# A change to a kernel

A Trainium2 kernel in raw Bass. Each change is traced through the code before it is run; then its result is given, and at the end why.

## The inputs

From the reference program:

~~~python
D_MODEL = 1024
BATCH = 1
SEQ = 256
DEPTH = 2
N_MIXERS = 4
ALPHA = (2 * DEPTH) ** 0.25
BETA = (8 * DEPTH) ** -0.25
LN_EPS = 1e-5
ML_HEADS = 4
ML_DV = D_MODEL // ML_HEADS
ML_DK = ML_DV // 2
ML_CHUNK = 64
ML_IN = 2 * ML_HEADS * ML_DK + 2 * D_MODEL + 4 * ML_HEADS
GLA_HEADS = 4
GLA_DK = D_MODEL // 2 // GLA_HEADS
GLA_DV = D_MODEL // GLA_HEADS
GLA_RANK = 16
GLA_TAU = 16.0
GLA_CHUNK = 32
GLA_IN = 2 * GLA_HEADS * GLA_DK + 2 * D_MODEL + 2 * GLA_RANK
LRU_WIDTH = D_MODEL
LRU_BLOCKS = 4
LRU_BW = LRU_WIDTH // LRU_BLOCKS
CONV_WIDTH = 4
LRU_C = 8.0
LRU_IN = 2 * LRU_WIDTH
MLA_HEADS = 8
MLA_NOPE = 128
MLA_ROPE = 64
MLA_DV = 128
MLA_Q_RANK = 384
MLA_KV_RANK = 256
MLA_IN = MLA_Q_RANK + MLA_KV_RANK + MLA_ROPE
ROPE_THETA = 10000.0
Q_BLOCK = 128
N_EXPERTS = 16
EXPERT_FF = 1024
CAPACITY_FACTOR = 2
N_MLSTM = (DEPTH - 0 + N_MIXERS - 1) // N_MIXERS
N_GLA = (DEPTH - 1 + N_MIXERS - 1) // N_MIXERS
N_LRU = (DEPTH - 2 + N_MIXERS - 1) // N_MIXERS
DEPTH_2 = 1
def setup_inputs(seed=0):
    out = dict(first_inputs(seed))
    for name, value in second_inputs(seed + 1).items():
        if name != "x":
            out[name + "_2"] = value
    return out
def setup_inputs(seed=0):
    import zlib
    import numpy as np
    out = dict(_drawn_inputs(seed))
    spreads = {}
    factors = {'mlstm_norm_g': 8.0,
     'gla_gate_b': 5.401,
     'gla_norm_g': 8.0,
     'attn_norm_2': 7.44,
     'ffn_norm_2': 3.907,
     'conv_b_2': 3.917,
     'final_norm_2': 2.865}
    for name, (base, spread) in spreads.items():
        noise = np.random.default_rng([zlib.crc32(name.encode()), seed]).standard_normal(out[name].shape)
        drawn = base * np.exp(spread * noise) if base else spread * noise
        out[name] = __import__('jax').numpy.asarray(drawn.astype(out[name].dtype))
    for name, factor in factors.items():
        out[name] = (out[name] * factor).astype(out[name].dtype)
    return out
~~~

## The kernel

This version passes the check below. Parts that the changes do not touch are left out, as marked.

~~~python
import math
from contextlib import ExitStack
import numpy as np
import concourse.bass as bass
from concourse import mybir
ALU = mybir.AluOpType
ACT = mybir.ActivationFunctionType
AX = mybir.AxisListType
F32 = mybir.dt.float32
U8 = mybir.dt.uint8
P = 128
S = 256
TT = S // P
D = 1024
KC = D // P
DEPTH = 2
ALPHA = (2 * DEPTH) ** 0.25
LN_EPS = 1e-5
RMS_EPS = 1e-6
BIG = 1e30
H = 4
DK = 128
DV = 256
VW = DV + 1
GLA_TAU = 16.0
RANK = 16
E = 16
CAP = 2 * S // E
EG = P // CAP
NG = E // EG
AH = 16
AD = 64
BUCKETS = 32
MAXDIST = 128
FF = 2816
FB = FF // P
UPT = FF // S
SLOTS = 8
TILE = 4096
TPE = 6
T_MLSTM = 0
T_MOE = [8, 112]
T_GLA = 104
T_QKV = 208
T_WO = 214
T_UP = 216
T_DOWN = T_UP + UPT
N_DOWN = (FB + 3) // 4
LEVELS = [64, 32, 16, 8, 4, 2, 1]
WROW = 3 * P
def constants():
    i = np.arange(P)
    ident = np.eye(P, dtype=np.float32)
    flip = ident[::-1].copy()
    after = np.where(i[:, None] > i[None, :], BIG, 0).astype(np.float32)
    before = np.where(i[:, None] < i[None, :], BIG, 0).astype(np.float32)
    slots = np.tile(np.arange(1, CAP + 1, dtype=np.float32), (P, 1))
    n = np.arange(DEPTH * E)
    logit_of = (i[:, None] % (DEPTH * E) == n[None, :]).astype(np.float32)
    main = np.concatenate([ident, flip, after, before, slots, logit_of], 1)
    n = np.arange(64)
    masks = np.zeros((P, 2, len(LEVELS), 64), np.float32)
# ... lines 63 to 67 left out
    dist = np.arange(S)[::-1]
    half = BUCKETS // 2
    nf = np.maximum(dist, 1).astype(np.float32)
    large = half + (np.log(nf / np.float32(half)) / np.float32(math.log(MAXDIST / half))
                    * np.float32(BUCKETS - half)).astype(np.int32)
    bucket = np.where(dist < half, dist, np.minimum(large, BUCKETS - 1))
    onehot = (np.arange(BUCKETS)[:, None] == bucket[None, :]).astype(np.float32)
    return main, masks.reshape(P, -1), onehot
def build(nc, t, out):
    with ExitStack() as ctx:
        build_in(nc, t, out, ctx)
def build_in(nc, t, out, ctx):
    def sem(name):
        return ctx.enter_context(nc.semaphore(name))
    def sbuf(name, cols, dt=F32):
        return ctx.enter_context(nc.sbuf_tensor(name, [P, cols], dt))
    ring = sbuf("weight_ring", SLOTS * TILE)
    consts = sbuf("consts", 4 * P + CAP + DEPTH * E)
    ident = consts[:, 0:P]
    flip = consts[:, P:2 * P]
    mask_after = consts[:, 2 * P:3 * P]
    mask_before = consts[:, 3 * P:4 * P]
    slot_ids = consts[:, 4 * P:4 * P + CAP]
    logit_of = consts[:, 4 * P + CAP:4 * P + CAP + DEPTH * E]
    ones = sbuf("ones", 8)
    ln_eps, rms_eps = ones[:, 1:2], ones[:, 2:3]
    router_t = sbuf("router", DEPTH * KC * E)
    level_masks = sbuf("level_masks", 2 * len(LEVELS) * 64, U8)
    x_tok_t = sbuf("x_tok", TT * D)
    xT_t = sbuf("xT", KC * S)
    acc_t = sbuf("acc", TT * D)
# ... lines 99 to 102 left out
    room = sbuf("phase_room", 9600)
    x_tok = x_tok_t[:, :].rearrange("p (t d) -> p t d", t=TT)
    acc = acc_t[:, :].rearrange("p (t d) -> p t d", t=TT)
    xT = xT_t[:, :].rearrange("p (k s) -> p k s", k=KC)
    gain_row = gb_t[:, 0:D]
    bias_row = gb_t[:, D:2 * D]
    def rooms(*sizes):
        at, got = 0, []
        for n in sizes:
            got.append(room[:, at:at + n])
            at += n
        assert at <= 9600, at
        return got
# ... lines 116 to 137 left out
    b_t = mix_t[:, 0:2 * H * S]
    b_cum = b_t.rearrange("p (n s) -> p n s", s=S)
    q_dec = mix_t[:, 2048:3072].rearrange("p (d n) -> p d n", d=2)
    wglr = wglr_t[:, :].rearrange("p (k n) -> p k n", k=KC)
    k_dec = acc_t[:, :].rearrange("p (d n) -> p d n", d=2)
    diffs = gate[:, :, 512:1024]
    gate_w_sb = room[0:2 * RANK, 7840:8864].rearrange("p (d n) -> p d n", d=2)
    gate_b_rows = room[0:8, 8864:8992]
    glrT = room[0:2 * RANK, 8992:9248]
    attn_row = room[:, 7840:8864]
    gate_b_cols = small[:, 80:88]
    A = gb_t[:, :].rearrange("p (s h t) -> p s h t", s=TT, h=H)
    (xin_t, sel_t, selg_t, turned_t, hid, silu_g, exp_t, aff_t,
     affT_t, work_t, picked_t, part_t) = rooms(
        1024, 1024, S, 2 * S, S, S, 1024, 32, 256, 256, 256, S)
    xinT = xin_t.rearrange("p (k n) -> p k n", k=KC)
    sel = sel_t.rearrange("p (t n) -> p t n", t=TT)
    selg = selg_t.rearrange("p (t n) -> p t n", t=TT)
    hidT = turned_t[:, 0:S].rearrange("p (c n) -> p c n", c=2)
    selT = turned_t[:, S:2 * S]
    w_router = router_t[:, :].rearrange("p (k l n) -> p k l n", l=DEPTH, k=KC)
    aff = aff_t.rearrange("p (t e) -> p t e", t=TT)
    top8 = small[0:E, 160:192]
    row_max_r = small[:, 136:138]
    row_sum_r = small[:, 138:140]
    inv_sum_r = small[:, 140:142]
    aqk_t, av_t, prob_t, probT_t = rooms(16 * S, TT * D, 768, 768)
    aqk = aqk_t.rearrange("p (n s) -> p n s", s=S)
    av = av_t.rearrange("p (t d) -> p t d", t=TT)
    probs = prob_t.rearrange("p (b n) -> p b n", b=2)
    probsT = probT_t.rearrange("p (b n) -> p b n", b=2)
    bias_flip = acc_t[:, :].rearrange("p (b h n) -> p b h n", b=2, h=4)
    neg_max = small[:, 144:148]
    prob_sum = small[:, 148:152]
    inv_prob = small[:, 152:156]
    rel_T = room[0:BUCKETS, 8900:8916]
    dist_hot = room[0:BUCKETS, 8400:8400 + S]
# ... lines 175 to 182 left out
    PS = [ctx.enter_context(nc.psum_tensor(f"bank{i}", [P, 512], F32)) for i in range(8)]
    bias_dram = nc.dram_tensor("bias_rows_dram", (AH, WROW), F32, kind="Internal")
    landed = [sem(f"landed{i}") for i in range(SLOTS)]
    tile_used = sem("tile_used")
    ident_landed = sem("ident_landed")
# ... lines 188 to 208 left out
    dve_seq, act_seq = sem("dve_seq"), sem("act_seq")
# ... lines 210 to 228 left out
    prod_done = sem("prod_done")
    placed = sem("placed")
    diag_done, diag_placed = sem("diag_done"), sem("diag_placed")
    gla_out = sem("gla_out")
    logits_part, logits_copied = sem("logits_part"), sem("logits_copied")
    logits_done = sem("logits_done")
    router_max, aff_exp, aff_ready = (
        sem("router_max"), sem("aff_exp"), sem("aff_ready"))
    affT_done = sem("affT_done")
    slots_ready, slotsT_done = sem("slots_ready"), sem("slotsT_done")
    sel_ready = sem("sel_ready")
    alpha_x = sem("alpha_x")
    xin_done, xin_act, xin_dve = (
        sem("xin_done"), sem("xin_act"), sem("xin_dve"))
    selg_ready = sem("selg_ready")
    turned_copied = sem("turned_copied")
    exp_act, exp_dve = sem("exp_act"), sem("exp_dve")
    silu_done = sem("silu_done")
    hid_done = sem("hid_done")
    turned = sem("turned")
    comb_done = sem("comb_done")
    relb_done, relb_copied, relb_stored = sem("relb_done"), sem("relb_copied"), sem("relb_stored")
    bias_landed = [sem("bias_landed0"), sem("bias_landed1")]
    s_done, max_done, probs_exp, p_ready = sem("s_done"), sem("max_done"), sem("probs_exp"), sem("p_ready")
    pt_done, pt_copied, o_done, o_copied = sem("pt_done"), sem("pt_copied"), sem("o_done"), sem("o_copied")
    convT_done, convT_copied = sem("convT_done"), sem("convT_copied")
    taps_done, conv_done, ff_silu, ff_ready = sem("taps_done"), sem("conv_done"), sem("ff_silu"), sem("ff_ready")
    out_landed = sem("out_landed")
    def slot(n):
        s = n % SLOTS
        return ring[:, s * TILE:(s + 1) * TILE]
    def arrived(pe, n, more=0):
        pe.wait_ge(landed[n % SLOTS], 16 * (n // SLOTS + 1) + more)
    class Chain:
        def __init__(self, eng, s):
            self.eng, self.s, self.n = eng, s, 0
        def link(self, ins):
            self.n += 1
            ins.then_inc(self.s, 1)
            self.eng.wait_ge(self.s, self.n)
    U_X0, U_Y0, U_M0, U_X1, U_Y1, U_M1, U_ATT, U_FFN, U_OUT = range(9)
    def tokens_count(use, tt):
        if use == U_ATT:
            return TT * (use - 1) + 2 * (tt + 1)
        return TT * (use - 1 + (use >= U_ATT)) + tt + 1
    def taken(stage, i):
        return (0, 4, 6)[stage] + i + 1
    def pieces_before(layer):
        return 4 * layer
    HEAD_NORMS, LAYER_NORMS, RMS_NORMS = (0, 3), (1, 2, 4, 5), (6, 7, 8)
    def root_count(n, tt):
        if n in (LAYER_NORMS[3], RMS_NORMS[0]):
            return TT * LAYER_NORMS[3] + 2 * tt + (1 if n == LAYER_NORMS[3] else 2)
        return TT * n + tt + 1
    def var_count(n, tt):
        return TT * n + tt + 1
    block = ctx.enter_context(nc.Block())
    @block.sync
    def _(sp):
        def free(n):
            if n >= SLOTS:
                sp.wait_ge(tile_used, n - SLOTS + 1)
        def load(n, src, dst=None):
            free(n)
            sp.dma_start(slot(n) if dst is None else dst, src).then_inc(landed[n % SLOTS], 16)
        def columns(n, w, first, count):
            v = w.rearrange("(k p) n -> p k n", p=P)
            for j in range(count):
                load(n + j, v[:, :, first + 512 * j:first + 512 * (j + 1)],
                     slot(n + j).rearrange("p (k n) -> p k n", k=KC))
        def experts(layer):
            ws = [t[w][layer].rearrange("e (r k p) n -> e r p k n", p=P, k=4)
                  for w in ("moe_w_gate", "moe_w_up", "moe_w_down")]
            base = T_MOE[layer]
            with sp.Fori(0, NG) as g:
                for j in range(EG):
                    for c in range(TPE):
                        n = TPE * j + c
                        sp.wait_ge(tile_used, g * (EG * TPE) + (base + n - SLOTS + 1))
                        sp.dma_start(slot(n).rearrange("p (k n) -> p k n", k=4),
                                     ws[c // 2][bass.ds(g * EG + j, 1), c % 2].rearrange("e p k n -> p (e k) n")
                                     ).then_inc(landed[n % SLOTS], 16)
        for tt in range(TT):
            sp.dma_start(x_tok[:, tt], t["x"][0, tt * P:(tt + 1) * P]).then_inc(x_landed[tt], 16)
            if tt == 0:
                sp.dma_start(ident, t["const_main"][:, 0:P]).then_inc(ident_landed, 16)
        w_in = t["mlstm_w_in"][0].rearrange("(k p) n -> p k n", p=P)
        for c, s_ in ((0, first_half_landed), (S, landed[0])):
            sp.dma_start(slot(0).rearrange("p (k n) -> p k n", k=KC)[:, :, c:c + S], w_in[:, :, c:c + S]
                         ).then_inc(s_, 16)
        columns(T_MLSTM + 1, t["mlstm_w_in"][0], 512, 1)
        sp.dma_start(wgate, w_in[:, :, 3072:3088]).then_inc(small_landed[0], 16)
        sp.dma_start(gate_bias, t["mlstm_gate_b"][0].rearrange("a b (c o) -> (a b c) o", o=1)
                     ).then_inc(small_landed[0], 16)
        sp.dma_start(rel_T, t["rel_bias_2"].rearrange("h b -> b h"), allow_slow_non_contiguous=True
                     ).then_inc(small_landed[1], 16)
        sp.dma_start(dist_hot, t["const_onehot"]).then_inc(small_landed[1], 16)
        sp.dma_start(consts[:, P:], t["const_main"][:, P:]).then_inc(const_landed, 16)
        columns(T_MLSTM + 2, t["mlstm_w_in"][0], 1024, 4)
        columns(T_MLSTM + 6, t["mlstm_w_out"][0], 0, 2)
# ... lines 329 to 339 left out
        for i in range(UPT):
            n = T_UP + i
            free(n)
            dst = slot(n).rearrange("p (k h n) -> p k h n", k=KC, h=2)
            for h in range(2):
                sp.dma_start(dst[:, :, h, :], up[:, :, h, S * i:S * (i + 1)]).then_inc(landed[n % SLOTS], 16)
        down = t["w_down_2"][0].rearrange("(k p) n -> p k n", p=P)
        for i in range(N_DOWN):
            n = T_DOWN + i
            k = min(4, FB - 4 * i)
            load(n, down[:, 4 * i:4 * i + k, :], slot(n)[:, 0:k * D].rearrange("p (k n) -> p k n", k=k))
    def up_landed(n):
        twice = sum(1 for m in range(T_UP, min(n + 1, T_DOWN)) if m % SLOTS == n % SLOTS)
        return 16 * (n // SLOTS + 1 + twice)
    @block.gpsimd
    def _(pool):
        def row(dst, src, s):
            pool.dma_start(dst, src.partition_broadcast(P)).then_inc(s, 16)
        def norm_rows(g, b):
            row(gain_row, g, rows_landed)
            row(bias_row, b, rows_landed)
# ... lines 361 to 364 left out
        nc.gpsimd.memset(bias_rows[:, S:WROW], -BIG).then_inc(ones_ready, 1)
        pool.wait_ge(landed[0], 16)
        masks_f32 = acc_t[:, 0:2 * len(LEVELS) * 64]
        pool.dma_start(masks_f32, t["const_masks"]).then_inc(small_landed[2], 16)
        row(ng_t[:, :], t["mlstm_norm_g"][0], gain_landed)
        for layer in range(DEPTH):
# ... lines 371 to 379 left out
        def output_gate(layer, part):
            pool.wait_ge(piece_out, pieces_before(layer) + (4 if layer else 0) + 2 + part)
            pool.wait_ge(gain_landed, 16 * (layer + 1))
            c = slice(512 * min(part, 1), 512 * min(part, 1) + 512)
            for i in (range(TT) if part == 0 else (part - 1,)):
                last = nc.gpsimd.tensor_tensor(gate[:, i, c], gate[:, i, c], ng_t[:, c], ALU.mult)
            last.then_inc(gate_ready, 1)
        def moe_small(layer, u_moe):
            pool.wait_ge(tokens_ready, tokens_count(u_moe, TT - 1))
            for i in range(TT):
                last = nc.gpsimd.tensor_scalar(acc[:, i], x_tok[:, i], ALPHA, 0.0, ALU.mult, ALU.add)
            last.then_inc(alpha_x, 1)
            norm_rows(t["ln_g"][layer, 1], t["ln_b"][layer, 1])
# ... lines 393 to 436 left out
        for g in range(AH // 4):
            if g >= 2:
                pool.wait_ge(s_done, 4 * (g - 1))
            src = bass.AP(bias_dram, 4 * g * WROW, [[1, P], [WROW, 4], [1, S]])
            pool.dma_start(bias_flip[:, g % 2], src).then_inc(bias_landed[g % 2], 16)
        for tt in range(TT):
            pool.wait_ge(tokens_ready, tokens_count(U_OUT, tt))
# ... lines 444 to 446 left out
    def _(pe):
        mm = nc.tensor.matmul
        turn = nc.tensor.transpose
        def turn_tile(src, use, i):
            if use == U_X0:
                pe.wait_ge(x_landed[i], 16)
# ... lines 453 to 460 left out
            if i == 1:
                pe.wait_ge(tr_dve, use + 1)
        def transposes(src, use):
            for i in range(TT):
                turn_tile(src, use, i)
# ... lines 466 to 488 left out
        def piece(layer, n, p, bank, chunks=range(KC)):
# ... lines 490 to 595 left out
        def gla():
            turn_tile(x_tok, U_X1, 0)
            piece(1, T_GLA, 0, PS[0])
            turn_tile(x_tok, U_X1, 1)
            pe.wait_ge(small_landed[5], 16)
            for k in range(KC):
# ... lines 602 to 606 left out
            pe.wait_ge(small_landed[3], 48)
            turn(PS[5][:, 0:8], gate_b_rows, ident[0:8, 0:8]).then_inc(glr_done, 1)
            pe.wait_ge(glr_copied, 2)
            for n in range(2 * H):
# ... lines 611 to 625 left out
            for i in range(2 * (len(LEVELS) + 1)):
                d = i % 2
                if d == 0:
                    n, half = 4 + i // 4, (i // 2) % 2
                    if n >= 6 and half == 0:
                        pe.wait_ge(piece_out, pieces_before(1) + n - 1)
                    piece(1, T_GLA + 4 + (n - 4) // 2, n, PS[2 + n % 2], range(4 * half, 4 * half + 4))
                pe.wait_ge(scaled_done, i + 1)
                if i >= 2:
# ... lines 635 to 654 left out
        def moe(layer, use):
            transposes(x_tok, use)
            pe.wait_ge(router_landed, 16 * DEPTH)
            for k in range(KC):
# ... lines 659 to 665 left out
                last = mm(PS[1][:, tt * E:(tt + 1) * E], part_t[:, tt * P:(tt + 1) * P],
                          logit_of[:, layer * E:(layer + 1) * E], start=True, stop=True)
            last.then_inc(logits_done, 1)
            pe.wait_ge(aff_ready, layer + 1)
            for tt in range(TT):
                last = turn(PS[2][0:E, tt * P:(tt + 1) * P], aff[:, tt, :], ident)
            last.then_inc(affT_done, 1)
            pe.wait_ge(alpha_x, layer + 1)
            for tt in range(TT):
                for i in range(2):
                    mm(PS[4 + 2 * tt + i][:, :], ident, acc[:, tt, i * 512:(i + 1) * 512],
                       start=True, stop=True, skip_group_check=True)
            pe.wait_ge(slots_ready, layer + 1)
            for tt in range(TT):
                last = turn(PS[3][:, tt * E:(tt + 1) * E], picked_t[0:E, tt * P:(tt + 1) * P], ident[0:E, 0:E])
            last.then_inc(slotsT_done, 1)
            pe.wait_ge(sel_ready, 2 * layer + 1)
            base, n0, m0 = T_MOE[layer], E * layer, NG * layer
            with pe.Fori(0, NG) as g:
                def gather(half):
                    for k in range(4 * half, 4 * half + 4):
                        for tt in range(TT):
                            last = mm(PS[half][:, (k % 4) * P:(k % 4 + 1) * P], x_tok[:, tt, k * P:(k + 1) * P],
                                      sel[:, tt, bass.ts(g, P)], start=(tt == 0), stop=(tt == TT - 1))
                    last.then_inc(xin_done, 1)
                gather(0)
                for j in range(EG):
                    def tile(c):
                        n = TPE * j + c
                        pe.wait_ge(landed[n % SLOTS], g * (16 * EG * TPE // SLOTS)
                                   + 16 * ((base + n) // SLOTS + 1))
                        return slot(n).rearrange("p (k n) -> p k n", k=4)
                    def up_products(c, r, bank):
                        w = tile(c + r)
                        for k in range(4):
                            for q in range(4):
                                last = mm(bank[q * CAP:(q + 1) * CAP, 0:S],
                                          xinT[:, 4 * r + k, j * CAP:(j + 1) * CAP],
                                          w[:, k, q * S:(q + 1) * S],
                                          start=(r == 0 and k == 0), stop=(r == 1 and k == 3),
                                          skip_group_check=True)
                        last.then_inc(tile_used, 1)
                    if j == 0:
                        pe.wait_ge(xin_act, g + (m0 + 1))
                    pe.wait_ge(silu_done, g * EG + (n0 + j + 1))
                    up_products(0, 0, PS[2])
                    if j == 0:
                        gather(1)
                        pe.wait_ge(xin_dve, g + (m0 + 1))
                    up_products(0, 1, PS[2])
                    pe.wait_ge(hid_done, g * EG + (n0 + j + 1))
                    for r in range(2):
                        up_products(2, r, PS[3])
                    pe.wait_ge(selg_ready, g * EG + (n0 + j + 1))
                    pe.wait_ge(silu_done, g * EG + (n0 + j + 2))
                    for tt in range(TT):
                        turn(PS[2][:, S + tt * P:S + (tt + 1) * P], selg[:, tt], ident)
                    pe.wait_ge(hid_done, g * EG + (n0 + j + 2))
                    for c in range(2):
                        last = turn(PS[2][:, c * P:(c + 1) * P], hid[:, c * P:(c + 1) * P], ident)
                    last.then_inc(turned, 1)
                    pe.wait_ge(turned_copied, g * EG + (n0 + j + 1))
                    for r in range(2):
                        w = tile(4 + r)
                        for i in range(2):
                            for k in range(4):
                                kk = 4 * r + k
                                last = mm(PS[i][k * CAP:(k + 1) * CAP, :],
                                          hidT[:, kk % 2, (kk // 2) * CAP:(kk // 2 + 1) * CAP],
                                          w[:, k, i * 512:(i + 1) * 512],
                                          start=(r == 0), stop=(r == 1), skip_group_check=True)
                        last.then_inc(tile_used, 1)
                    pe.wait_ge(exp_act, g * EG + (n0 + j + 1))
                    pe.wait_ge(exp_dve, g * EG + (n0 + j + 1))
                    for tt in range(TT):
                        for i in range(2):
                            last = mm(PS[4 + 2 * tt + i][:, :], selT[:, tt * P:(tt + 1) * P],
                                      exp_t[:, i * 512:(i + 1) * 512], start=False, stop=True,
                                      skip_group_check=True)
                        last.then_inc(comb_done, 1)
        def attention():
            for tt in range(TT):
                turn_tile(acc, U_ATT, tt)
                if tt == 0:
                    arrived(pe, T_QKV)
                w = slot(T_QKV).rearrange("p (k n) -> p k n", k=KC)
                for k in range(KC):
                    last = mm(PS[4 + tt][:, :], xT[:, k, tt * P:(tt + 1) * P], w[:, k, :],
                              start=(k == 0), stop=(k == KC - 1))
            last.then_inc(tile_used, 1)
            for i in range(1, 6):
# ... lines 757 to 773 left out
            def turn_probs(h):
                pe.wait_ge(p_ready, h + 1)
                if h >= 2:
                    pe.wait_ge(pt_copied, h - 1)
                b, pr = PS[6 + h % 2], probs[:, h % 2]
                for c in range(3):
                    last = turn(b[:, c * P:(c + 1) * P], pr[:, c * P:(c + 1) * P], ident)
                last.then_inc(pt_done, 1)
            def values(h):
                pe.wait_ge(pt_copied, h + 1)
                if h % 2 == 0 and h >= 4:
                    pe.wait_ge(o_copied, h // 2 - 1)
                r = slice(AD * (h % 2), AD * (h % 2 + 1))
                b, pT = PS[(h // 2) % 2], probsT[:, h % 2]
                mm(b[r, 0:S], av[:, 0, h * AD:(h + 1) * AD], pT[:, 0:S], start=True, stop=False,
                   skip_group_check=True)
                mm(b[r, P:S], av[:, 1, h * AD:(h + 1) * AD], pT[:, S:S + P], start=False, stop=True,
                   skip_group_check=True).then_inc(o_done, 1)
# ... lines 792 to 802 left out
        def ffn():
            def up(n, bank_pair, tokens):
                w = slot(n).rearrange("p (k n) -> p k n", k=KC)
                for c in range(4):
                    at = (c % 2) * S
                    for k in range(KC):
                        last = mm(PS[bank_pair + c // 2][:, at + tokens.start:at + tokens.stop],
                                  w[:, k, c * P:(c + 1) * P], xT[:, k, tokens],
                                  start=(k == 0), stop=(k == KC - 1), skip_group_check=True)
                return last
            for tt in range(TT):
                turn_tile(acc, U_FFN, tt)
                if tt == 0:
                    pe.wait_ge(landed[T_UP % SLOTS], up_landed(T_UP))
                last = up(T_UP, 0, slice(tt * P, (tt + 1) * P))
            last.then_inc(tile_used, 1)
            pe.wait_ge(small_landed[4], 64)
            for j in range(4):
                last = turn(PS[6][:, j * 2 * FB:(j + 1) * 2 * FB], conv_rows[:, j, :], ident[0:2 * FB, 0:2 * FB])
            last.then_inc(convT_done, 1)
            for i in range(1, UPT):
                n = T_UP + i
                pe.wait_ge(landed[n % SLOTS], up_landed(n))
                if i >= 3:
                    pe.wait_ge(conv_done, i - 2)
                up(n, 2 * (i % 3), slice(0, S)).then_inc(tile_used, 1)
            pe.wait_ge(conv_done, (UPT - 3) // 3 * 3 + 3)
            for i in range(N_DOWN):
                n = T_DOWN + i
                pe.wait_ge(ff_ready, min(2 * i + 2, UPT))
                pe.wait_ge(landed[n % SLOTS], up_landed(n))
                w = slot(n).rearrange("p (k n) -> p k n", k=4)
                for tt in range(TT):
                    for k in range(4 * i, min(4 * i + 4, FB)):
# ... lines 837 to 851 left out
    def _(act):
        f = nc.scalar.activation
        chain = Chain(act, act_seq)
        link = chain.link
        def copy_turned(use, tt):
            for b in ((0, 1), (2,))[tt]:
                act.wait_ge(tr_done, 4 * use + b + 1)
                half = 4 * (b % 2)
                f(xT[:, half:half + 4, tt * P:(tt + 1) * P], PS[b][:, :].rearrange("p (k n) -> p k n", k=4), ACT.Copy
                  ).then_inc(tr_act, 1)
        def copy_transposes(use):
            for tt in range(TT):
                copy_turned(use, tt)
# ... lines 865 to 880 left out
        def take_values(n, bank):
            act.wait_ge(piece_done, pieces_before(1) + n + 1)
            f(v_aug[:, n % 2, 2 * (n // 2):2 * (n // 2 + 1), 0:DV], bank[:, :].rearrange("p (h w) -> p h w", w=DV),
              ACT.Copy).then_inc(piece_out, 1)
        def take_gate(first, n, bank, fn):
            act.wait_ge(piece_done, first + n + 1)
            c = slice((n // 2) * 512, (n // 2 + 1) * 512)
            if n == 0:
                f(gate[:, 0, c], bank[:, :], ACT.Copy).then_inc(piece_out, 1)
            elif n >= 2:
                f(gate[:, n % 2, c], bank[:, :], fn).then_inc(piece_out, 1)
            else:
                act.wait_ge(piece_out, first + n)
                f(gate[:, 0, c], gate[:, 0, c], fn)
                f(gate[:, 1, c], bank[:, :], fn).then_inc(piece_out, 1)
        def root(norm, tt, heads=1):
            c = slice(tt * heads, (tt + 1) * heads)
            act.wait_ge(var_ready, var_count(norm, tt))
            f(deviation[:, c], meanvar[:, c, 1], ACT.Sqrt, bias=ln_eps).then_inc(root_done, 1)
        def roots(norm, heads=1):
            for tt in range(TT):
                root(norm, tt, heads)
        def mlstm():
            copy_transposes(U_X0)
            take_projection(0, T_MLSTM, 0)
            act.wait_ge(relb_done, 1)
            f(bias_rows[:, 0:S], PS[7][0:AH, 0:S], ACT.Copy).then_inc(relb_copied, 1)
            act.wait_ge(gates_done, 1)
            f(gates_all, PS[4][0:16, 0:S], ACT.Identity, bias=gate_bias).then_inc(gates_biased, 1)
# ... lines 910 to 913 left out
            for i in range(1, 4):
                take_projection(0, T_MLSTM + i, i)
                if i == 1:
                    act.wait_ge(gate_columns, 1)
                    f(a_cols, PS[7][:, 0:16], ACT.Copy)
                    link(f(floor_cols, PS[7][:, 16:32], ACT.Exp, scale=-1.0))
                    act.sem_inc(gate_scalars, 1)
# ... lines 921 to 941 left out
        def gla():
            copy_turned(U_X1, 1)
            act.wait_ge(glr_done, 1)
            f(glrT, PS[4][0:2 * RANK, 0:S], ACT.Copy).then_inc(glr_copied, 1)
            for n in range(2):
                take_values(n, PS[n])
            take_projection(1, T_GLA + 1, 0)
            act.wait_ge(glr_done, 2)
            f(gate_b_cols, PS[5][:, 0:8], ACT.Copy).then_inc(glr_copied, 1)
            act.wait_ge(z_ready, 1)
            link(f(acc_t[:, :], b_t, ACT.Abs))
# ... lines 953 to 977 left out
        def moe(layer, use):
            copy_turned(use, 1)
            act.wait_ge(logits_part, layer + 1)
            f(part_t, PS[0][:, 0:S], ACT.Copy).then_inc(logits_copied, 1)
            act.wait_ge(router_max, layer + 1)
            for tt in range(TT):
                last = f(aff[:, tt, :], PS[1][:, tt * E:(tt + 1) * E], ACT.Exp, bias=row_max_r[:, tt:tt + 1],
                         accum_out=row_sum_r[:, tt:tt + 1])
            last.then_inc(aff_exp, 1)
            base, n0, m0 = T_MOE[layer], E * layer, NG * layer
            with act.Fori(0, NG) as g:
                act.wait_ge(xin_done, g * 2 + (2 * m0 + 1))
                f(xin_t[:, 0:512], PS[0][:, :], ACT.Copy).then_inc(xin_act, 1)
                for j in range(EG):
                    act.wait_ge(tile_used, g * (EG * TPE) + (base + TPE * j + 2))
                    act.wait_ge(hid_done, g * EG + (n0 + j + 1))
                    f(silu_g, PS[2][:, 0:S], ACT.Silu).then_inc(silu_done, 1)
                    act.wait_ge(turned, g * EG + (n0 + j + 2))
                    act.wait_ge(comb_done, g * (2 * EG) + (2 * (n0 + j) + 1))
                    f(turned_t, PS[2][:, :], ACT.Copy).then_inc(turned_copied, 1)
                    act.wait_ge(tile_used, g * (EG * TPE) + (base + TPE * j + 6))
                    f(exp_t[:, 0:512], PS[0][:, :], ACT.Copy).then_inc(exp_act, 1)
            root(LAYER_NORMS[2 * layer + 1], 0)
            if layer == 0:
                copy_turned(U_X1, 0)
            else:
                rms_root(0, 0)
                copy_turned(U_ATT, 0)
            root(LAYER_NORMS[2 * layer + 1], 1)
        def rms_root(u, tt):
            c, r = slice(tt, tt + 1), slice(2 + tt, 3 + tt)
            act.wait_ge(x_sum, TT * u + tt + 1)
            link(f(acc[:, tt], x_tok[:, tt], ACT.Square, accum_out=square_sum[:, c]))
            f(deviation[:, r], square_sum[:, c], ACT.Sqrt, scale=1.0 / D, bias=rms_eps).then_inc(root_done, 1)
        def attention():
            rms_root(0, 1)
            copy_turned(U_ATT, 1)
            for i in range(6):
                take_projection(2, T_QKV + i, i)
            def exps(h):
                act.wait_ge(max_done, h + 1)
                if h >= 2:
                    act.wait_ge(pt_done, h - 1)
                b, c = PS[2 + h % 4], 2 * (h % 2)
                f(probs[:, h % 2, 0:P], b[:, 0:P], ACT.Exp, bias=neg_max[:, c:c + 1],
                  accum_out=prob_sum[:, c:c + 1])
                f(probs[:, h % 2, P:P + S], b[:, P:P + S], ACT.Exp, bias=neg_max[:, c + 1:c + 2],
                  accum_out=prob_sum[:, c + 1:c + 2]).then_inc(probs_exp, 1)
            exps(0)
            for h in range(AH):
# ... lines 1028 to 1030 left out
                if h >= 2:
                    act.wait_ge(o_done, h - 1)
                f(probsT[:, h % 2], PS[6 + h % 2][:, 0:3 * P], ACT.Copy).then_inc(pt_copied, 1)
        def ffn():
            for tt in range(TT):
                rms_root(1, tt)
                copy_turned(U_FFN, tt)
            act.wait_ge(convT_done, 1)
            f(convw_t, PS[6][:, 0:8 * FB], ACT.Copy).then_inc(convT_copied, 1)
            act.wait_ge(convT_copied, 1)
            def taps(i):
                act.wait_ge(tile_used, T_UP + i + 1)
                if i >= 2:
                    act.wait_ge(ff_ready, i - 1)
                for c in range(4):
                    n = 2 * i + c % 2 + FB * (c // 2)
                    last = f(conv[:, i % 2, c], PS[2 * (i % 3) + c // 2][:, (c % 2) * S:(c % 2 + 1) * S],
                             ACT.Identity, scale=conv_cols[:, 2, n:n + 1], bias=conv_cols[:, 3, n:n + 1])
                last.then_inc(taps_done, 1)
# ... lines 1050 to 1065 left out
    def _(dve):
        v = nc.vector
        chain = Chain(dve, dve_seq)
        link = chain.link
        def copy_transposes(use):
            dve.wait_ge(tr_done, 4 * use + 4)
            v.tensor_copy(xT[:, 4:8, P:S], PS[3][:, :].rearrange("p (k n) -> p k n", k=4)).then_inc(tr_dve, 1)
        def take_projection(stage, n, i):
            dve.wait_ge(tile_used, n + 1)
            b = PS[2 * (i % 2) + 1]
            if stage == 2:
                if 1 <= i < 5:
                    last = v.tensor_scalar(aqk_t[:, (4 * i - 2) * S:4 * i * S], b[:, :],
                                           AD ** -0.5 if i < 3 else 1.0, None, ALU.mult)
                else:
                    last = v.tensor_copy(av[:, 1, (i // 5) * 512:(i // 5 + 1) * 512], (PS[5] if i == 0 else b)[:, :])
            elif i < 2:
                last = v.tensor_scalar(qkT_t[:, i * H * S + 512:(i + 1) * H * S], b[:, :],
                                       DK ** -0.5 if i == 0 else 1.0, None, ALU.mult)
            else:
                last = v.tensor_copy(v_aug[:, 1, 2 * (i - 2):2 * (i - 1), 0:DV],
                                     b[:, :].rearrange("p (h w) -> p h w", w=DV))
            last.then_inc(proj_dve, 1)
        def head_norm(layer, tt, src):
            n0 = tt * H
            dve.wait_ge(root_done, root_count(HEAD_NORMS[layer], tt))
            link(v.reciprocal(inv_spread[:, n0:n0 + H], deviation[:, n0:n0 + H]))
            for h in range(H):
                last = v.tensor_scalar(PS[4 + 2 * tt + h // 2][:, (h % 2) * DV:(h % 2 + 1) * DV], src(h),
                                       meanvar[:, n0 + h, 0:1], inv_spread[:, n0 + h:n0 + h + 1],
                                       ALU.subtract, ALU.mult)
            link(last)
            dve.wait_ge(gate_ready, 3 * layer + 2 + tt)
# ... lines 1099 to 1102 left out
        def layer_norm(use, tt, first_half_done=False):
# ... lines 1104 to 1123 left out
            def add(tt, j):
                return v.scalar_tensor_tensor(PS[4 + 2 * tt + j][:, :], x_tok[:, tt, j * 512:(j + 1) * 512], ALPHA,
                                              PS[4 + 2 * tt + j][:, :], ALU.mult, ALU.add)
# ... lines 1127 to 1148 left out
            def along(ap, d):
                r = ap[:, d * S:(d + 1) * S]
                return r if d == 0 else r[:, ::-1]
# ... lines 1152 to 1161 left out
            def weigh(h):
                dve.wait_ge(decay_done, h + 1)
                dve.wait_ge(scores_done, h + 1)
                w, sc = decay[:, h % 2], PS[6]
                for d, c, n, q in ((0, 0, 256, 0), (0, 256, 128, 384), (1, 0, 128, 0), (1, 128, 256, 256)):
                    last = v.tensor_tensor(w[:, d, c:c + n], w[:, d, c:c + n], sc[:, q:q + n], ALU.mult)
                last.then_inc(weights_done, 1)
# ... lines 1169 to 1207 left out
        def gla():
# ... lines 1209 to 1228 left out
            def scale(i):
# ... lines 1230 to 1237 left out
                v.tensor_tensor(q_dec[:, d].rearrange("p (n l) -> p n l", l=L), qv[:, :, hq, :],
                                PS[4 + 2 * d][:, :].rearrange("p (n l) -> p n l", l=L), ALU.mult)
                v.tensor_tensor(ko[:, :, hk, :], kv[:, :, hk, :],
                                PS[5 + 2 * d][:, :].rearrange("p (n l) -> p n l", l=L), ALU.mult
                                ).then_inc(scaled_done, 1)
            def place(i):
# ... lines 1244 to 1250 left out
                else:
                    mask = level_masks[:, (d * len(LEVELS) + i // 2 - 1) * 64:(d * len(LEVELS) + i // 2) * 64]
                    for s in range(TT):
                        to = A[:, s, :, s * P:(s + 1) * P].rearrange("p h (n w l) -> p h n w l", w=2, l=L)
                        src = PS[d][:, s * H * 64:(s + 1) * H * 64]
                        pick = mask.rearrange("p (n l) -> p n l", l=L).unsqueeze(1)
                        last = v.copy_predicated(to[:, :, :, 1 - d, :], pick.to_broadcast([P, H, 64 // L, L]),
                                                 src.rearrange("p (h n l) -> p h n l", h=H, l=L))
                last.then_inc(placed, 1)
            for tt in range(TT):
                dve.wait_ge(diag_done, tt + 1)
                last = v.scalar_tensor_tensor(A[:, tt, :, tt * P:(tt + 1) * P],
                                              PS[2 + tt][:, :].rearrange("p (h n) -> p h n", h=H), 2.0,
                                              ident.unsqueeze(1).to_broadcast([P, H, P]), ALU.mult, ALU.mult)
            last.then_inc(diag_placed, 1)
            dve.wait_ge(diag_placed, 1)
# ... lines 1267 to 1274 left out
                def out_of(h):
                    return PS[4 + 2 * tt + h // 2][:, (h % 2) * DV:(h % 2 + 1) * DV]
# ... lines 1277 to 1287 left out
        def rms(u, tt, gain):
            n = 2 + tt
            dve.wait_ge(root_done, root_count(RMS_NORMS[u], tt))
            link(v.reciprocal(inv_spread[:, n:n + 1], deviation[:, n:n + 1]))
            if tt == 0:
                dve.wait_ge(*((attn_row_landed, 16), (rows_landed, 32 * 4 + 16), (gain_landed, 48))[u])
            v.scalar_tensor_tensor(acc[:, tt], x_tok[:, tt], inv_spread[:, n:n + 1], gain,
                                   ALU.mult, ALU.mult).then_inc(tokens_ready, 1)
        def moe(layer, use):
            copy_transposes(use)
# ... lines 1298 to 1302 left out
            for tt in range(TT):
                last = v.tensor_scalar(aff[:, tt, :], aff[:, tt, :], inv_sum_r[:, tt:tt + 1], None, ALU.mult)
            last.then_inc(aff_ready, 1)
            dve.wait_ge(affT_done, layer + 1)
            work, pick, count = affT_t[0:E, :], picked_t[0:E, :], work_t[0:E, :]
            for r in range(CAP // 8):
                top, left = top8[:, 8 * r:8 * r + 8], PS[2][0:E, 0:S] if r == 0 else work
                link(v.max(top, left))
                link(v.match_replace(work, top, left, -1.0))
            link(v.tensor_scalar(pick, work, 0.0, None, ALU.is_lt))
            link(v.tensor_tensor_scan(count, ones[0:E, 0:1].to_broadcast([E, S]), pick, 0.0, ALU.mult, ALU.add))
            v.tensor_tensor(pick, pick, count, ALU.mult).then_inc(slots_ready, 1)
            dve.wait_ge(slotsT_done, layer + 1)
            for e0, e1 in ((0, EG), (EG, E)):
                for tt in range(TT):
                    last = v.tensor_tensor(
                        sel[:, tt, e0 * CAP:e1 * CAP].rearrange("p (e c) -> p e c", c=CAP),
                        slot_ids.unsqueeze(1).to_broadcast([P, e1 - e0, CAP]),
                        PS[3][:, tt * E + e0:tt * E + e1].unsqueeze(2).to_broadcast([P, e1 - e0, CAP]),
                        ALU.is_equal)
                last.then_inc(sel_ready, 1)
            dve.wait_ge(sel_ready, 2 * layer + 2)
            base, n0, m0 = T_MOE[layer], E * layer, NG * layer
            with dve.Fori(0, NG) as g:
                for j in range(EG):
                    dve.wait_ge(turned, g * EG + (n0 + j + 1))
                    for tt in range(TT):
                        last = v.tensor_tensor(
                            selg[:, tt].rearrange("p (q c) -> p q c", c=CAP),
                            sel[:, tt, bass.ds(g * P + j * CAP, CAP)].unsqueeze(1).to_broadcast([P, 4, CAP]),
                            aff[:, tt, bass.ds(g * EG + j, 1)].unsqueeze(2).to_broadcast([P, 4, CAP]), ALU.mult)
                    last.then_inc(selg_ready, 1)
                    if j == 0:
                        dve.wait_ge(xin_done, g * 2 + (2 * m0 + 2))
                        v.tensor_copy(xin_t[:, 512:1024], PS[1][:, :]).then_inc(xin_dve, 1)
                    dve.wait_ge(silu_done, g * EG + (n0 + j + 2))
                    dve.wait_ge(tile_used, g * (EG * TPE) + (base + TPE * j + 4))
                    v.tensor_tensor(hid, silu_g, PS[3][:, 0:S], ALU.mult).then_inc(hid_done, 1)
                    dve.wait_ge(tile_used, g * (EG * TPE) + (base + TPE * j + 6))
                    dve.wait_ge(comb_done, g * (2 * EG) + (2 * (n0 + j) + 1))
                    v.tensor_copy(exp_t[:, 512:1024], PS[1][:, :]).then_inc(exp_dve, 1)
            for tt in range(TT):
                dve.wait_ge(comb_done, 2 * (n0 + E) + tt)
                layer_norm(2 * layer + 1, tt)
                if layer == 1:
                    dve.wait_ge(tokens_ready, tokens_count(U_ATT, tt) - 1)
                    dve.sem_inc(x_sum, 1)
                    rms(0, tt, attn_row)
        def add_to_stream(u, n, gain):
            for tt in range(TT):
                if tt == 0:
                    dve.wait_ge(out_rows, u + 2)
                else:
                    dve.wait_ge(tile_used, n + 1)
                for j in range(2):
                    dst = x_tok[:, tt, j * 512:(j + 1) * 512]
                    last = v.tensor_tensor(dst, dst, PS[4 + 2 * tt + j][:, :], ALU.add)
                last.then_inc(x_sum, 1)
                dve.wait_ge(x_sum, TT * u + tt + 1)
                rms(u, tt, gain)
        def attention():
# ... lines 1364 to 1366 left out
            def maxima(h):
                dve.wait_ge(s_done, h + 1)
                b, c = PS[2 + h % 4], 2 * (h % 2)
                v.tensor_reduce(neg_max[:, c:c + 1], b[:, 0:P], AX.X, ALU.max, negate=True)
                v.tensor_reduce(neg_max[:, c + 1:c + 2], b[:, P:P + S], AX.X, ALU.max, negate=True
                                ).then_inc(max_done, 1)
            maxima(0)
            for h in range(AH):
# ... lines 1375 to 1378 left out
                link(v.reciprocal(inv_prob[:, c:c + 2], prob_sum[:, c:c + 2]))
                v.tensor_scalar(pr[:, 0:P], pr[:, 0:P], inv_prob[:, c:c + 1], None, ALU.mult)
                v.tensor_scalar(pr[:, P:P + S], pr[:, P:P + S], inv_prob[:, c + 1:c + 2], None, ALU.mult
                                ).then_inc(p_ready, 1)
                if h % 2 == 0 and h >= 2:
# ... lines 1384 to 1386 left out
        def copy_heads(pair):
            dve.wait_ge(o_done, 2 * pair + 2)
            v.tensor_copy(xT[:, pair, :], PS[pair % 2][:, 0:S]).then_inc(o_copied, 1)
        def ffn():
            copy_transposes(U_FFN)
            dve.wait_ge(convT_copied, 1)
            def convolve(i):
                dve.wait_ge(taps_done, i + 1)
                for back in (1, 2):
                    for c in range(4):
                        n = 2 * i + c % 2 + FB * (c // 2)
                        u = PS[2 * (i % 3) + c // 2][:, (c % 2) * S:(c % 2 + 1) * S - back]
                        dst = conv[:, i % 2, c, back:S]
                        last = v.scalar_tensor_tensor(dst, u, conv_cols[:, 2 - back, n:n + 1], dst, ALU.mult, ALU.add)
                    if back == 1:
                        link(last)
                last.then_inc(conv_done, 1)
            convolve(0)
            for i in range(UPT):
# ... lines 1406 to 1408 left out
                dve.wait_ge(conv_done, i + 1)
                v.tensor_tensor(ffh[:, 2 * i:2 * i + 2, :], conv[:, i % 2, 0:2], conv[:, i % 2, 2:4], ALU.mult
                                ).then_inc(ff_ready, 1)
            add_to_stream(2, T_DOWN + N_DOWN - 1, ng_t[:, :])
        dve.sem_inc(hid_done, 1)
        mlstm()
        moe(0, U_M0)
# ... lines 1416 to 1419 left out
_INS = ["x", "mlstm_w_in", "mlstm_gate_b", "mlstm_norm_g", "mlstm_w_out", "gla_w_in", "gla_gate_w",
# ... lines 1421 to 1423 left out
def kernel(**inputs):
# ... lines 1425 to 1430 left out
    tensors = {name: nc.dram_tensor(f"in_{name}", a.shape, mybir.dt.from_np(a.dtype), kind="ExternalInput").ap()
               for name, a in arrays.items()}
    out = nc.dram_tensor("out_x", (1, S, D), F32, kind="ExternalOutput").ap()
# ... lines 1434 to 1437 left out
~~~

## The check

Each version is built for the chip and then run in the instruction-level simulator with its race detector on. The run must end, and the outputs must be finite and agree with the reference within bounds. A version can fail by a data race, a semaphore race, a deadlock, NaN or inf, wrong values, a read of memory that it has not written, or a refusal by the build. The simulator fills memory that was never written with NaN and refuses most reads of bytes that still belong to an earlier tile.

## Change 1, to the kernel above

~~~diff
--- before.py
+++ after.py
@@ -153,7 +153,8 @@
     xinT = xin_t.rearrange("p (k n) -> p k n", k=KC)
     sel = sel_t.rearrange("p (t n) -> p t n", t=TT)
     selg = selg_t.rearrange("p (t n) -> p t n", t=TT)
-    hidT = turned_t[:, 0:S].rearrange("p (c n) -> p c n", c=2)
+    hid_blocks = hid.rearrange("p (n k) -> p k n", k=KC)
+    hidT = turned_t[:, 0:S].rearrange("p (k n) -> p k n", k=KC)
     selT = turned_t[:, S:2 * S]
     w_router = router_t[:, :].rearrange("p (k l n) -> p k l n", l=DEPTH, k=KC)
     aff = aff_t.rearrange("p (t e) -> p t e", t=TT)
@@ -244,7 +245,7 @@
     turned_copied = sem("turned_copied")
     exp_act, exp_dve = sem("exp_act"), sem("exp_dve")
     silu_done = sem("silu_done")
-    hid_done = sem("hid_done")
+    hid_written, hid_done = sem("hid_written"), sem("hid_done")
     turned = sem("turned")
     comb_done = sem("comb_done")
     relb_done, relb_copied, relb_stored = sem("relb_done"), sem("relb_copied"), sem("relb_stored")
@@ -297,7 +298,7 @@
                 load(n + j, v[:, :, first + 512 * j:first + 512 * (j + 1)],
                      slot(n + j).rearrange("p (k n) -> p k n", k=KC))
         def experts(layer):
-            ws = [t[w][layer].rearrange("e (r k p) n -> e r p k n", p=P, k=4)
+            ws = [t[w][layer].rearrange("e (p r k) n -> e r p (k n)", p=P, k=4)
                   for w in ("moe_w_gate", "moe_w_up", "moe_w_down")]
             base = T_MOE[layer]
             with sp.Fori(0, NG) as g:
@@ -305,9 +306,8 @@
                     for c in range(TPE):
                         n = TPE * j + c
                         sp.wait_ge(tile_used, g * (EG * TPE) + (base + n - SLOTS + 1))
-                        sp.dma_start(slot(n).rearrange("p (k n) -> p k n", k=4),
-                                     ws[c // 2][bass.ds(g * EG + j, 1), c % 2].rearrange("e p k n -> p (e k) n")
-                                     ).then_inc(landed[n % SLOTS], 16)
+                        src = ws[c // 2][bass.ds(g * EG + j, 1), c % 2].rearrange("e p n -> p (e n)")
+                        sp.dma_start(slot(n), src).then_inc(landed[n % SLOTS], 16)
         for tt in range(TT):
             sp.dma_start(x_tok[:, tt], t["x"][0, tt * P:(tt + 1) * P]).then_inc(x_landed[tt], 16)
             if tt == 0:
@@ -681,11 +681,12 @@
             last.then_inc(slotsT_done, 1)
             pe.wait_ge(sel_ready, 2 * layer + 1)
             base, n0, m0 = T_MOE[layer], E * layer, NG * layer
+            x_chunk = x_tok_t[:, :].rearrange("p (t n k) -> p t k n", t=TT, k=KC)
             with pe.Fori(0, NG) as g:
                 def gather(half):
                     for k in range(4 * half, 4 * half + 4):
                         for tt in range(TT):
-                            last = mm(PS[half][:, (k % 4) * P:(k % 4 + 1) * P], x_tok[:, tt, k * P:(k + 1) * P],
+                            last = mm(PS[half][:, (k % 4) * P:(k % 4 + 1) * P], x_chunk[:, tt, k, :],
                                       sel[:, tt, bass.ts(g, P)], start=(tt == 0), stop=(tt == TT - 1))
                     last.then_inc(xin_done, 1)
                 gather(0)
@@ -719,22 +720,18 @@
                     pe.wait_ge(selg_ready, g * EG + (n0 + j + 1))
                     pe.wait_ge(silu_done, g * EG + (n0 + j + 2))
                     for tt in range(TT):
-                        turn(PS[2][:, S + tt * P:S + (tt + 1) * P], selg[:, tt], ident)
+                        last = turn(PS[2][:, S + tt * P:S + (tt + 1) * P], selg[:, tt], ident)
+                    last.then_inc(turned, 1)
                     pe.wait_ge(hid_done, g * EG + (n0 + j + 2))
-                    for c in range(2):
-                        last = turn(PS[2][:, c * P:(c + 1) * P], hid[:, c * P:(c + 1) * P], ident)
-                    last.then_inc(turned, 1)
-                    pe.wait_ge(turned_copied, g * EG + (n0 + j + 1))
                     for r in range(2):
                         w = tile(4 + r)
                         for i in range(2):
                             for k in range(4):
-                                kk = 4 * r + k
-                                last = mm(PS[i][k * CAP:(k + 1) * CAP, :],
-                                          hidT[:, kk % 2, (kk // 2) * CAP:(kk // 2 + 1) * CAP],
+                                last = mm(PS[i][k * CAP:(k + 1) * CAP, :], hidT[:, 4 * r + k, :],
                                           w[:, k, i * 512:(i + 1) * 512],
                                           start=(r == 0), stop=(r == 1), skip_group_check=True)
                         last.then_inc(tile_used, 1)
+                    pe.wait_ge(turned_copied, g * EG + (n0 + j + 1))
                     pe.wait_ge(exp_act, g * EG + (n0 + j + 1))
                     pe.wait_ge(exp_dve, g * EG + (n0 + j + 1))
                     for tt in range(TT):
@@ -994,7 +991,7 @@
                     f(silu_g, PS[2][:, 0:S], ACT.Silu).then_inc(silu_done, 1)
                     act.wait_ge(turned, g * EG + (n0 + j + 2))
                     act.wait_ge(comb_done, g * (2 * EG) + (2 * (n0 + j) + 1))
-                    f(turned_t, PS[2][:, :], ACT.Copy).then_inc(turned_copied, 1)
+                    f(selT, PS[2][:, S:2 * S], ACT.Copy).then_inc(turned_copied, 1)
                     act.wait_ge(tile_used, g * (EG * TPE) + (base + TPE * j + 6))
                     f(exp_t[:, 0:512], PS[0][:, :], ACT.Copy).then_inc(exp_act, 1)
             root(LAYER_NORMS[2 * layer + 1], 0)
@@ -1337,7 +1334,9 @@
                         v.tensor_copy(xin_t[:, 512:1024], PS[1][:, :]).then_inc(xin_dve, 1)
                     dve.wait_ge(silu_done, g * EG + (n0 + j + 2))
                     dve.wait_ge(tile_used, g * (EG * TPE) + (base + TPE * j + 4))
-                    v.tensor_tensor(hid, silu_g, PS[3][:, 0:S], ALU.mult).then_inc(hid_done, 1)
+                    v.tensor_tensor(hid, silu_g, PS[3][:, 0:S], ALU.mult).then_inc(hid_written, 1)
+                    dve.wait_ge(hid_written, g * EG + (n0 + j + 1))
+                    v.transpose(hidT, hid_blocks).then_inc(hid_done, 1)
                     dve.wait_ge(tile_used, g * (EG * TPE) + (base + TPE * j + 6))
                     dve.wait_ge(comb_done, g * (2 * EG) + (2 * (n0 + j) + 1))
                     v.tensor_copy(exp_t[:, 512:1024], PS[1][:, :]).then_inc(exp_dve, 1)
~~~

### Trace

1. Hunks in order.
   - Views: `hidT` becomes [p, 8, 32] over `turned_t[:, 0:S]`; new `hid_blocks` views `hid` as [p, 8, 32] with element step 8.
   - Semaphore `hid_written` is added.
   - `experts`: weight rows are split `(p r k)` instead of `(r k p)`, and the DMA becomes [P, 4096] into `slot(n)`.
   - `gather`: the stationary operand becomes `x_chunk[:, tt, k, :]`.
   - PE: the two `hid` transposes go; `turned` moves to the `selg` transposes; the `turned_copied` wait moves below the down products.
   - ACT copies only `selT` from `PS[2][:, S:2S]`.
   - DVE increments `hid_written`, waits on it, then `v.transpose(hidT, hid_blocks)` increments `hid_done`.

2. Do gathered inputs and gate/up weights still contract over the same model dimension? With r = 2 and k = 4, weight row d is 8p + 4r + k. Tile r holds at `w[p, k]` row 8p + 4r + k: p = 0, r = 0, k = 0 is row 0; p = 5, r = 1, k = 2 is 46; p = 127, r = 1, k = 3 is 1023. `x_chunk` splits D as `(n k)`, so chunk kk gives column 8n + kk, and the product lands on PSUM partition n. `xinT[:, 4 * r + k]` at partition 5 with kk = 6 is column 46. They match. The router reads `xT` and its own tiles, which keep the old order; no printed consumer mixes the two.

3. Is the DMA's shape right? `e r p (k n)` merges k and n, contiguous in DRAM: 4 × 1024 = 4096 elements, 16 KiB per partition. After the dynamic slice, `e` has size 1, so `p (e n)` is [128, 4096], equal to `slot(n)` = [128, TILE]. The readers view the slot as `(k n)` with k = 4, the same byte order. Every expert tile is loaded in this loop (8 to 103 for layer 0), and the +16 per tile is unchanged. Partitions come from dim 0 on the SBUF side. Closed.

4. Does the block transpose yield the down operand? `PS[2]` and `PS[3]` hold FF index f = 256q + n at partition 32q + c, column n. The down tile needs f = 8p + kk at partition p, hence p = 32q + n // 8 and kk = n % 8. `hid_blocks[32q + c, kk, m]` is `hid[32q + c, 8m + kk]`. The Trainium skill's Vector engine page says the VectorE transpose gives independent 32×32 blocks. Each kk run is exactly 32 long and CAP is 32, so block (q, kk) puts that value at `hidT[32q + m, kk, c]`. For q = 3, m = 31, kk = 7: p = 127, f = 1023, from column 255. Correct. The lhsT slice is [128, 32], and the output fills quadrant k of `PS[i]`; the sum over four quadrants happens in the combine through the four copies in `selg`, as before. No cross-quadrant move is needed.

5. Are the new operands legal? The transpose reads and writes SBUF at start partition 0, with equal [128, 8, 32] fp32 shapes; it has one input, so the two-input quadrant hazard does not arise. The strided view (step 8 elements, 32 bytes) is a free-dimension step within the row. The skill says nothing about strided access for this instruction; nothing printed forbids it. The stationary `x_chunk` slice is [128, 128] with free step 8, also an ordinary free step. A residual builder doubt stays, no fault shown.

6. Is `hid` visible to the transpose? The skill warns that the DVE drain does not make a same-engine read after write safe. The write increments `hid_written`; the wait is `g * EG + (n0 + j + 1)`. First trip 1; g = 1, j = 0 gives 5 (EG = 4); last of layer 0 is 16; layer 1 starts at 17. The sole incrementer is that instruction, starting at 0, so each wait means the current write.

7. Does `hid_done` keep its meaning? `dve.sem_inc(hid_done, 1)` seeds 1; after the first expert it is 2, which PE awaits with n0 + j + 2. The increment now follows the transpose, which follows the completed multiply, so it still covers the reads of `silu_g` and `PS[3]`. ACT's overwrite of `silu_g` and PE's next writes of `PS[3]` both wait n0 + j + 1 and stay protected.

8. Could the next transpose overwrite `hidT` under the down products? PE's two down groups are the fifth and sixth `tile_used` increments of the expert. DVE waits `base + TPE * j + 6` before its `exp_t` copy, earlier in its program than the next multiply and transpose. For j = 0, layer 0 that is 14; the next transpose follows. Matmuls complete in program order per the TensorE page, so the increment covers all of them. The same chain orders the old transpose's read of `hid` before its rewrite, because PE waited on `hid_done` first.

9. Does the moved `turned` still protect `selg` and `PS[2]`? Its increment sits on the second `selg` transpose. DVE waits n0 + j + 1 before rewriting `selg`, meaning the previous transposes finished; the seed of one is in unseen lines and its count per expert is unchanged. ACT waits n0 + j + 2 before reading `PS[2][:, S:2S]`. PE wrote that half only after `silu_done` n0 + j + 2, so ACT's earlier read of the bank is finished. During ACT's copy PE works in `PS[0]` and `PS[1]`, different banks.

10. Can PE re-enter `PS[2]` while ACT copies? The `turned_copied` wait, now after the down products, precedes the combine and therefore the next expert's `up_products(0, 0, PS[2])`. It also precedes the combine's read of `selT`. ACT's rewrite of `selT` waits `comb_done` 2(n0 + j) + 1, as before. Dropping the wait before the down products exposes nothing: `PS[0]` and `PS[1]` were released by `xin_act`, `xin_dve`, or the previous `exp_act` and `exp_dve`.

11. Is there a cycle? ACT after silu needs only `turned`, which needs `selg_ready` and `silu_done`. DVE sends `selg_ready` before it waits for silu and the up products. PE then needs `hid_done`, whose path needs `tile_used` +4, already issued. Down products release +6 for both copies. The loop closes without a mutual wait.

12. Does `hidT` alias an earlier phase's data now that DVE is the writer? It covers room columns 2304 to 2559, `hid` the 2816 to 3071 that DVE already writes at this point. Earlier PE work precedes the `tile_used` value DVE waits for, and earlier ACT work precedes `silu_done`. The mixers' room map is partly left out, so its occupants cannot be named. Later attention reuse follows the expert loop.

13. The riskiest new access is DVE's write of `hidT` against PE's reads; `dve.wait_ge(tile_used, g * (EG * TPE) + (base + TPE * j + 6))` closes it, and `hid_done` closes the forward direction. Index algebra agrees at every sampled point. The forecast is a pass, with leftover doubt on the builder's acceptance of the strided transpose.

Verdict before the run: it passes the check (chance of passing: 87 in 100).

### Result

The version passed the check. It also gave the right result on a Trainium2 chip.

## Why change 1 passed

A near version failed with a data race:

~~~text
RaceCondition: Single-core race (core 0)
READ(phase_room) without proper synchronization with prior op WRITE(phase_room) which is DVE instruction #164, but this READ is only synchronized with DVE instructions through #163.
Prior Instruction I-4241 : DVE TensorTensor wait:S[tile_used]>=R[DVE_tmp_4238] out=[dt.float32@phase_room_set+2816:[[9600, 128], [1, 256]]] in=[dt.float32@phase_room_set+3072:[[9600, 128], [1, 256]], dt.float32@bank3_set:[[512, 128], [1, 256]]] op=AluOpType.mult  update:S[dve_seq]++1
[cut]
~~~

From that version to this one:

~~~diff
--- before.py
+++ after.py
@@ -246,5 +246,5 @@
     exp_act, exp_dve = sem("exp_act"), sem("exp_dve")
     silu_done = sem("silu_done")
-    hid_done = sem("hid_done")
+    hid_written, hid_done = sem("hid_written"), sem("hid_done")
     turned = sem("turned")
     comb_done = sem("comb_done")
@@ -1335,5 +1335,6 @@
                     dve.wait_ge(silu_done, g * EG + (n0 + j + 2))
                     dve.wait_ge(tile_used, g * (EG * TPE) + (base + TPE * j + 4))
-                    link(v.tensor_tensor(hid, silu_g, PS[3][:, 0:S], ALU.mult))
+                    v.tensor_tensor(hid, silu_g, PS[3][:, 0:S], ALU.mult).then_inc(hid_written, 1)
+                    dve.wait_ge(hid_written, g * EG + (n0 + j + 1))
                     v.transpose(hidT, hid_blocks).then_inc(hid_done, 1)
                     dve.wait_ge(tile_used, g * (EG * TPE) + (base + TPE * j + 6))
~~~

The easiest place to break is DVE's read of `hid` in `v.transpose(hidT, hid_blocks)`, straight after DVE's own multiply writes it. The Trainium skill's Vector engine page states that the drain between two DVE instructions does not make a same-engine read after write safe, so a wait is needed. It must also name a new value on every trip of `dve.Fori(0, NG)`.

The passing version waits for `hid_written` at `g * EG + (n0 + j + 1)`. This gives 1 to 4 for g = 0 and 5 to 8 for g = 1. Layer 0 ends at 16. Only that multiply increments the semaphore, so each value names the current write.

The near version used `link`. `Chain` counts in Python (`self.n += 1`) and waits on that number, while the body is emitted once for four trips. On the first trip of layer 0 the number is right. From the second it is constant, while `dve_seq` has already passed it, so the wait holds nothing back. After that loop the Python count stays behind `dve_seq`, so layer 1's first trip is stale too.

The message fits. The prior op is the TensorTensor that writes `phase_room` at 2816 (`hid`) with `S[dve_seq]++1`, and the read is synchronized only through #163, not #164. The message as cut does not name the reader; it is likely the transpose, the only printed reader of `hid` left. The trip is not named either; by the code, likely the second or later.

The trace in hindsight. The forecast was right, and step 6 decided it: it named the same-engine read after write and recounted the `hid_written` values 1, 5, 16 and 17 correctly. It did not say why the loop variable in the wait matters, which is what the near run shows.

Step 11 is false at "needs only `turned`": ACT also waits `comb_done` at `g * (2 * EG) + (2 * (n0 + j) + 1)`, as step 10 itself notes. The wait `dve.wait_ge(comb_done, 2 * (n0 + E) + tt)` implies that `comb_done` starts at one, in lines left out. With that start the value is reached by the previous expert's combine, or by the start itself for the first expert, so no cycle follows.

Step 13 called DVE's write of `hidT` against PE's reads the riskiest new access; the near version failed instead at the `hid` write of step 6. Step 9 rested on an unseen seed of `turned`, and step 12 on a room map partly left out. The result settles step 5's doubt: the strided transpose was built, and the values came out right in the simulator and on the chip.

To carry over. When a same-engine producer and reader are added inside a `Fori` body and a wait orders them, check that the wait value grows with the loop variable, if nothing lowers the semaphore on each trip; there a helper that counts in Python, like `Chain`, goes stale from the second trip.
